# A change to a kernel

A Trainium2 kernel in Tile. Each change is traced through the code before it is run; then its result is given, and at the end why.

## The inputs

From the reference program:

~~~python
D_MODEL = 1024
BATCH = 1
SEQ = 512
DEPTH = 2
N_Q_HEADS = 8
N_KV_HEADS = 2
HEAD_DIM = 64
Q_GROUP = N_Q_HEADS // N_KV_HEADS
WINDOW = 128
BLOCK = 128
ROPE_THETA = 500000.0
ROT_DIM = HEAD_DIM // 4
ATTN_WIDTH = N_Q_HEADS * HEAD_DIM
KV_WIDTH = N_KV_HEADS * HEAD_DIM
NEG_INF = -1e30
CONV_WIDTH = D_MODEL // 2
CONV_K = 3
SSM_WIDTH = D_MODEL // 2
SSM_GROUP = 16
SSM_GROUPS = SSM_WIDTH // SSM_GROUP
SSM_STATE = 64
DT_MIN = 1e-3
DT_MAX = 1e-1
N_BRANCH = 3
GATE_WIDTH = N_BRANCH * D_MODEL
FFN_HIDDEN = -(-8 * D_MODEL // (3 * 256)) * 256
NORM_EPS = 1e-6
IN_SIZES = (ATTN_WIDTH, KV_WIDTH, KV_WIDTH, CONV_WIDTH, CONV_WIDTH, CONV_WIDTH, SSM_WIDTH, GATE_WIDTH)
IN_COLS = sum(IN_SIZES)
IN_SPLITS = tuple(int(v) for v in np.cumsum(IN_SIZES)[:-1])
DEPTH_2 = 1
ROPE_THETA_2 = 10000.0
EPS = 1e-6
ATTN_SCALE = HEAD_DIM ** -0.5
Q_BLOCK = 128
DSA_HEADS = 8
DSA_Q_RANK = 256
DSA_KV_RANK = 128
IDX_HEADS = 8
IDX_DIM = 64
DSA_TOPK_MAX = 256
NSA_HEADS = 8
CMP_BLOCK = 32
def setup_inputs(seed=0):
    out = dict(first_inputs(seed))
    for name, value in second_inputs(seed + 1).items():
        if name != "x":
            out[name + "_2"] = value
    return out
def setup_inputs(seed=0):
    import zlib
    import numpy as np
    out = dict(_drawn_inputs(seed))
    spreads = {}
    factors = {'b_gate': 5.421,
     'attn_sinks': 5.668,
     'ssm_a_re': 8.0,
     'ssm_b_re': 3.407,
     'ssm_b_im': 3.439,
     'ssm_c_re': 3.399,
     'ssm_c_im': 3.379,
     'ssm_log_dt': 2.7,
     'norm1_g_2': 3.794,
     'dsa_cq_g_2': 5.085,
     'dsa_ckv_g_2': 8.0,
     'idx_k_ln_g_2': 5.493,
     'idx_k_ln_b_2': 6.147,
     'dsa_qn_g_2': 8.0,
     'dsa_kn_g_2': 8.0,
     'nsa_cmp_pe_2': 8.0,
     'nsa_qn_g_2': 8.0,
     'nsa_kn_g_2': 8.0,
     'norm2_g_2': 8.0,
     'mem_norm_g_2': 8.0,
     'xq_norm_g_2': 8.0,
     'xk_norm_g_2': 8.0,
     'norm3_g_2': 9.64}
    for name, (base, spread) in spreads.items():
        noise = np.random.default_rng([zlib.crc32(name.encode()), seed]).standard_normal(out[name].shape)
        drawn = base * np.exp(spread * noise) if base else spread * noise
        out[name] = __import__('jax').numpy.asarray(drawn.astype(out[name].dtype))
    for name, factor in factors.items():
        out[name] = (out[name] * factor).astype(out[name].dtype)
    return out
~~~

## The kernel

This version passes the check below. Parts that the changes do not touch are left out, as marked.

~~~python
import math
from collections import deque
from contextlib import ExitStack
import numpy as np
import concourse.bass as bass
import concourse.tile as tile
from concourse import mybir
from concourse._compat import with_exitstack
FT = mybir.dt.float32
FR = mybir.dt.float32r
BF = mybir.dt.bfloat16
I32 = mybir.dt.int32
# ... lines 13 to 29 left out
def _head_pair_cols(n_heads, d, perm=None):
    p = np.arange(d) if perm is None else perm
# ... lines 32 to 34 left out
def _vec_layout():
# ... lines 36 to 61 left out
    for nm in ("dqn", "dkn", "nqn", "nk1", "nk2"):
# ... lines 63 to 71 left out
def _cst_layout():
# ... lines 73 to 75 left out
    for name, n in (("ident", 128), ("mask1", 256), ("maskc", 128), ("valid", 4), ("stack", 128),
                    ("ones2", 2), ("half2", 2), ("crope", 256)):
# ... lines 78 to 81 left out
def _constants():
# ... lines 83 to 99 left out
    put("half2", (np.arange(128)[:, None] // 64 == np.arange(2)[None, :]).astype(f))
# ... lines 101 to 114 left out
    C = np.concatenate([cos[:16], cos[:16], cos[16:], cos[16:]])
    S = np.concatenate([-sin[:16], sin[:16], -sin[16:], sin[16:]])
    rope[2] = np.concatenate([C, C])
    rope[3] = np.concatenate([S, S])
# ... lines 119 to 124 left out
def _host_pack(x, ins):
# ... lines 126 to 159 left out
    for nm, a in (("dqn", g["dsa_qn_g_2"][0]), ("dkn", g["dsa_kn_g_2"][0]), ("nqn", g["nsa_qn_g_2"][0]),
# ... lines 161 to 199 left out
    m["kc", 2] = kv[:, 0, 0].reshape(D, 128)
    m["vc", 2] = kv[:, 0, 1].reshape(D, 128)
# ... lines 202 to 206 left out
    m["uq", 2] = g["w_dsa_uq_2"][0][:, hd]
    m["iq", 2] = g["w_idx_q_2"][0][:, hd]
# ... lines 209 to 220 left out
    arrays = {
        "xT": x.reshape(L, D).T.reshape(8, 128, L),
        "vec": vec, "cst": c, "rope": rope,
        "sb": np.stack([np.stack([g[n][i].reshape(16, 2, 64, 16).transpose(1, 2, 0, 3).reshape(128, 256)
# ... lines 225 to 231 left out
def _pack_weights(specs, mats, n):
    out = np.zeros((n, 128, 1024), np.float32)
    for i, sp in enumerate(specs):
        for j, (key, k, c) in enumerate(sp):
            out[i, :, j * 128:(j + 1) * 128] = mats[key][k * 128:(k + 1) * 128, c * 128:(c + 1) * 128]
    return out
class _Net:
    RAW, HI, AHEAD = 3, 3, 2
    def __init__(self, ctx, tc, T, nch):
# ... lines 241 to 243 left out
        self.big = P("slots", bufs=1)
        self.wp = P("weights", bufs=1)
        self.cp = P("consts", bufs=1)
        self.sp = P("small", bufs=8)
        self.ps = P("psum", bufs=1, space=PSUM)
        self.dr = P("dram", bufs=1, space=DRAM)
# ... lines 250 to 258 left out
        self.ws = 0
        self.raw, self.hi = {}, {}
# ... lines 261 to 270 left out
    def rel(self, *ss):
        for s in ss:
            if isinstance(s, (list, tuple)):
                self.rel(*s)
            else:
                (self.free_r if s.dtype == FR else self.free_f).append(s)
    def mm(self, name="mm"):
        t = self.ps.tile([128, 512], FT, tag="mm", bufs=4, name=name)
        return t
    def sa(self, name="sa"):
        t = self.ps.tile([128, 512], FT, tag="sa", bufs=2, name=name)
        return t
    def sb(self, name="sb"):
        t = self.ps.tile([128, 512], FT, tag="sb", bufs=2, name=name)
        return t
    def small(self, n=8, dt=FT, tag="st", bufs=4):
        n8 = -(-n // 8) * 8
        t = self.sp.tile([128, n8], dt, tag=f"{tag}{n8}", bufs=bufs, name=tag)
        t = t[:, :n]
        return t
# ... lines 291 to 299 left out
    def _dma_(self):
        i = self.wd
        t = self.wp.tile([128, 1024], FT, tag="raw", bufs=self.RAW, name="raw")
# ... lines 303 to 305 left out
        self.raw[i] = t
        self.wd += 1
    def _split_(self):
        i = self.ws
        h = self.wp.tile([128, 1024], FR, tag="hi", bufs=self.HI, name="hi")
        lo = self.wp.tile([128, 1024], FR, tag="lo", bufs=self.HI, name="lo")
# ... lines 312 to 317 left out
        self.hi[i] = (h, lo)
        self.ws += 1
    def wnext(self, spec):
        i = self.wi
        self.specs.append(list(spec))
        while self.ws <= min(i + self.AHEAD - 1, self.nch - 1):
            while self.wd <= self.ws:
                self._dma()
            self._split()
        while self.wd <= min(self.ws + self.RAW - 1, self.nch - 1):
# ... lines 328 to 333 left out
    def presplit(self, n):
        while self.ws < min(n, self.nch, self.HI - 1):
            self._split_()
    def tick(self):
        for s in list(self.sides):
            try:
                next(s)
            except StopIteration:
                self.sides.remove(s)
    def side(self, g):
        self.sides.append(g)
        return g
    def run(self, g):
        for _ in g:
            self.tick()
    def drain(self, *gs):
        while any(g in self.sides for g in gs):
            self.tick()
    def prod(self, key, K, ms, rhs, evac, outer=True, kk=None, N=512):
        nc = self.nc
        ks = list(range(K)) if kk is None else list(kk)
        ms = list(ms)
        seq = []
        if outer:
            f = ms[:4]
            seq += [(k, m) for k in ks for m in f]
            ms = ms[4:]
        seq += [(k, m) for m in ms for k in ks]
        ps = {}
        for c0 in range(0, len(seq), 8):
            ch = seq[c0:c0 + 8]
            h, l = self.wnext([(self._key(key, m), k, self._col(key, m)) for k, m in ch])
            for j, (k, m) in enumerate(ch):
                first, last = k == ks[0], k == ks[-1]
                if first:
                    ps[m] = self.mm()
                rh, rl = rhs[k]
                wh, wl = h[:, j * 128:(j + 1) * 128], l[:, j * 128:(j + 1) * 128]
                p = ps[m][:, :N]
                nc.tensor.matmul(p, wh, rh, start=first, stop=False)
                nc.tensor.matmul(p, wh, rl, start=False, stop=False)
                nc.tensor.matmul(p, wl, rh, start=False, stop=last)
                if last:
                    evac(m, ps.pop(m))
            yield
    @staticmethod
    def _key(key, m):
        return key(m)[0] if callable(key) else key
    @staticmethod
    def _col(key, m):
        return key(m)[1] if callable(key) else m
    def split(self, src, g=None):
        nc = self.nc
        h, l = self.rslot(), self.rslot()
        nc.scalar.activation(h, src, AF.Copy, scale=1.0 if g is None else g)
        if g is None:
# ... lines 390 to 393 left out
    def v(self, name, i=0, n=1):
        s, _ = _vec_layout()[name]
# ... lines 396 to 399 left out
    def rsqrt(self, out, ps, n, scale, eps, p=128):
        nc = self.nc
        bufs = 2 if n <= 8 else 1
        a, y, t = [self.small(n, tag=g, bufs=bufs) for g in ("ra", "ry", "rt")]
        ii = self.small(n, I32, tag="ri", bufs=bufs)
        a, y, t, ii = a[:p], y[:p], t[:p], ii[:p]
        V = nc.vector
        V.tensor_scalar(a, ps, scale, eps, op0=OP.mult, op1=OP.add)
        V.tensor_scalar(ii, a.bitcast(I32), 1, None, op0=OP.logical_shift_right)
# ... lines 409 to 413 left out
    def few(self, out, lhs, rhs, start=True, stop=True):
        for c in range(0, 128, 32):
            self.nc.tensor.matmul(out[c:c + 32], lhs[:, c:c + 32], rhs, start=start, stop=stop,
                                  skip_group_check=True)
    def tok_sums(self, ps, src, nblk=4):
        for b in range(nblk):
            self.few(ps(b), src[:, b * 128:(b + 1) * 128], self.ones1)
    def bcast(self, r, out, psum, nblk=4, width=None):
        for b in range(nblk):
            self.nc.tensor.transpose(psum[:, b * 128:(b + 1) * 128], r(b), self.ident)
        if out is not None:
            self.nc.scalar.activation(out[:, :nblk * 128], psum[:, :nblk * 128], AF.Copy)
    def heads_back(self, src, t, dst):
        ps = self.sa("pt")
# ... lines 428 to 441 left out
    def norm_add(self, st, m, x, g, pool=False):
        nc = self.nc
        st["xg"][m] = self.split(x, g)
# ... lines 445 to 452 left out
    def norm_fin(self, st):
        st["rs"] = self.slot()
        yield
        ps = self.sb("nsum")
        self.tok_sums(lambda b: ps[:, b:b + 1], st["acc"])
        self.rel(st["acc"])
        r = self.small(4, tag="rs")
# ... lines 460 to 462 left out
        ps = self.sb("nb")
        self.bcast(lambda b: r[:, b:b + 1].to_broadcast([128, 128]), st["rs"], ps)
    def new_norm(self):
        return {"xg": [None] * 8}
def _gen_mix(N, i, X, st, st2, tab=None):
    nc, tc = N.nc, N.tc
    fin = N.side(N.norm_fin(st))
    next(fin)
    if tab is not None:
        N.side(tab)
    RS = st["rs"]
    xg = st["xg"]
    V, A, PE = nc.vector, nc.scalar, nc.tensor
# ... lines 476 to 485 left out
    g = N.prod(("u", i), 8, range(4), xg, ev_u)
    for _ in range(3):
        next(g)
        N.tick()
    N.drain(fin)
    N.run(g)
    C, S = N.slot(), N.slot()
    nc.sync.dma_start(C, N.T["rope"][0])
    nc.sync.dma_start(S, N.T["rope"][1])
    swap = [(p + 8 if p < 8 else p - 8 if p < 16 else p) for p in range(32)]
    qT, kv = [None] * 4, {}
    def rope(ps):
        r, s = N.slot(), N.slot()
        V.tensor_tensor(r, ps, RS, op=OP.mult)
        V.stream_shuffle(s, r, swap)
        V.tensor_tensor(r, r, C, op=OP.mult)
        V.tensor_tensor(s, s, S, op=OP.mult)
        V.tensor_tensor(r, r, s, op=OP.add)
        N.rel(s)
        return r
    def ev_kv(m, ps):
        if m == 0:
            kv["k"] = rope(ps)
        elif m == 1:
            vc = N.slot()
            V.tensor_tensor(vc, ps, RS, op=OP.mult)
            kv["vc"] = vc
        else:
            qT[m - 2] = rope(ps)
    ssm_side = N.side(_gen_ssm(N, i, Ud, Yd, Kd, out))
    N.run(N.prod(lambda m: ((("k", i), 0), (("v", i), 0))[m] if m < 2 else (("q", i), m - 2),
                 8, range(6), xg, ev_kv, outer=False))
    N.rel(C, S)
    att = N.side(_gen_attn1(N, i, qT, kv, out))
# ... lines 520 to 525 left out
        V.tensor_tensor(t, ps, RS, op=OP.mult)
# ... lines 527 to 542 left out
    N.run(N.prod(lambda k: ((("cc", "cx", "cb")[k % 3], i), k // 3), 8, range(12), xg, ev_c, outer=False))
    hb = N.small(24, tag="hb", bufs=2)
    V.tensor_scalar(hb, N.v(f"b_gate{i}", 0, 24), 0.5, None, op0=OP.mult)
    merged = [None] * 8
    def branch(b, key, y, last=None):
        Y = y
        for m0 in range(0, 8, 2):
# ... lines 550 to 555 left out
            def ev_y(m, ps):
                z = gt.pop(m)
                if merged[m] is None:
# ... lines 559 to 564 left out
                if last is not None and m >= 6:
                    last(m)
            yield from N.prod(("g%d" % b, i), 8, (m0, m0 + 1), xg, ev_g, outer=False)
            if last is not None and m0 == 6:
                N.rel(st["xg"])
                for m in range(6):
                    last(m)
            yield from N.prod((key, i), 4, (m0, m0 + 1), Y, ev_y, outer=False)
    N.run(branch(1, "co", yc))
    N.rel(yc)
    N.drain(att)
    N.run(branch(0, "ao", out["o"]))
    N.rel(out["o"])
    N.drain(ssm_side)
# ... lines 579 to 589 left out
        A.activation(t, ps, AF.Tanh, scale=0.5)
        V.scalar_tensor_tensor(t, t, 1.0, ys[m], op0=OP.add, op1=OP.mult)
        h, l = N.rslot(), N.rslot()
        A.activation(h, t, AF.Copy, scale=0.5)
        V.scalar_tensor_tensor(l, t, 0.5, h.bitcast(FT), op0=OP.mult, op1=OP.subtract)
        yg[m] = (h, l)
        N.rel(t, ys[m])
    N.run(N.prod(("glu", i), 4, range(4), ysp, ev_glu))
# ... lines 598 to 602 left out
    N.run(branch(2, "so", yg, fin_m))
    N.rel(yg, RS)
    def ev_mix(m, ps):
        V.scalar_tensor_tensor(X[m], ps, 0.5, X[m], op0=OP.mult, op1=OP.add)
        N.norm_add(st2, m, X[m], N.v(f"norm_ffn{i}", m))
    N.run(N.prod(("mix", i), 8, range(8), mg, ev_mix))
    N.rel(mg)
def _gen_attn1(N, i, qT, kv, out):
    nc = N.nc
    V, A, PE = nc.vector, nc.scalar, nc.tensor
    yield
    ps = N.sa("vt")
    vt = N.slot()
    for b in range(4):
        PE.transpose(ps[:, b * 128:(b + 1) * 128], kv["vc"][:, b * 128:(b + 1) * 128], N.ident)
    A.activation(vt, ps, AF.Copy)
    N.rel(kv["vc"])
    k = kv["k"]
    yield
    out["o"] = [(N.rslot(), N.rslot()) for _ in range(4)]
    def probs(n, P):
        off = 128 if n == 0 else 0
        den = N.small(32, tag="dn", bufs=2)
        for u in range(2):
            pp = [N.mm("s1").rearrange("p (h k) -> p h k", h=2) for h in range(2)]
            for w in range(2):
                for h in range(2):
                    hs = slice(64 * h, 64 * h + 64)
                    PE.matmul(pp[h][:, w, off:], qT[2 * u + w][hs, n * 128:(n + 1) * 128],
                              k[hs, n * 128 - 128 + off:(n + 1) * 128], start=True, stop=True)
            for h, ps in enumerate(pp):
                j = 4 * h + 2 * u
                q = N.small(8, tag="at")
# ... lines 636 to 658 left out
    def values(n, P):
        o = N.sb("ot")
        T = {}
        bs = [1] if n == 0 else [0, 1]
        for s in range(len(bs) + 1):
            if s < len(bs):
                for h in range(2):
                    pt = N.sa("pt")
# ... lines 667 to 682 left out
    for n in range(5):
        P = {}
        a = probs(n, P) if n < 4 else iter(())
        b = iter(()) if prev is None else values(n - 1, prev)
        while True:
            more = [next(g, 1) for g in (a, b)]
# ... lines 689 to 693 left out
def _ssm_tables(N, i):
    nc = N.nc
    V = nc.vector
# ... lines 697 to 704 left out
    def ts(a, s1, s2=None, op0=OP.mult, op1=None, out=None, dt=FT):
        o = new(dt) if out is None else out
        if s2 is None:
# ... lines 708 to 711 left out
    def tt(a, b, op, out=None):
        o = new() if out is None else out
        V.tensor_tensor(o, a, b, op=op)
        return o
    def stt(a, s, b, op0, op1, out=None):
        o = new() if out is None else out
        V.scalar_tensor_tensor(o, a, s, b, op0=op0, op1=op1)
# ... lines 719 to 731 left out
    def sincos(x):
# ... lines 733 to 737 left out
        r2 = tt(r, r, OP.mult)
        s = ts(r2, 2.755731922398589e-06)
        for k in (-1.984126984126984e-04, 8.333333333333333e-03, -1.6666666666666666e-01):
            stt(s, k, r2, OP.add, OP.mult, out=s)
        stt(s, 1.0, r, OP.add, OP.mult, out=s)
        c = ts(r2, -2.755731922398589e-07)
        for k in (2.48015873015873e-05, -1.388888888888889e-03, 4.1666666666666664e-02, -0.5):
            stt(c, k, r2, OP.add, OP.mult, out=c)
# ... lines 746 to 788 left out
        V.tensor_tensor(t1, xr, yr, op=OP.mult)
        V.tensor_tensor(t2, xi, yi, op=OP.mult)
        V.tensor_tensor(orr, t1, t2, op=OP.subtract)
        V.tensor_tensor(t1, xr, yi, op=OP.mult)
        V.tensor_tensor(t2, xi, yr, op=OP.mult)
        V.tensor_tensor(oi, t1, t2, op=OP.add)
# ... lines 795 to 803 left out
    nc.sync.dma_start(Br[:, :256], N.T["sb"][i, 0])
    nc.sync.dma_start(Bi[:, :256], N.T["sb"][i, 1])
# ... lines 806 to 814 left out
    for z, b in enumerate((BBr, BBi)):
        t = N.cp.tile([128, 16, 2, 16], FT, tag=f"bbz{z}", name="bbz")
        nc.gpsimd.memset(t, 0.0)
        for h in range(2):
            hs = slice(64 * h, 64 * h + 64)
            V.tensor_copy(t[hs, :, h], v3(b)[hs])
# ... lines 821 to 830 left out
    for _ in range(3):
# ... lines 832 to 846 left out
        hr, hi = Wr[:, :, h:h + 1], Wi[:, :, h:h + 1]
# ... lines 848 to 859 left out
    N.ssm_t[i] = T
def _gen_ssm(N, i, Ud, Yd, Kd, out):
    nc = N.nc
    V, A, PE, G = nc.vector, nc.scalar, nc.tensor, nc.gpsimd
# ... lines 864 to 872 left out
    for r in range(4):
# ... lines 874 to 884 left out
        V.tensor_tensor(v4(Xr), pw(PWr, 1), b3(BBr), op=OP.mult)
        V.tensor_tensor(v4(t1), pw(PWi, 1), b3(BBi), op=OP.mult)
        V.tensor_tensor(Xr, Xr, t1, op=OP.subtract)
        V.tensor_tensor(v4(Xi), pw(PWr, 1), b3(BBi), op=OP.mult)
        V.tensor_tensor(v4(t1), pw(PWi, 1), b3(BBr), op=OP.mult)
        V.tensor_tensor(Xi, Xi, t1, op=OP.add)
        yield
        BL = []
        for X in (Xr, Xi):
            ps = N.sb("bl")
# ... lines 895 to 902 left out
        ps = N.sb("v")
# ... lines 904 to 914 left out
        V.tensor_tensor(z2(ta), p2, wb(Wr), op=OP.mult)
        V.tensor_tensor(z2(tb), p2, wb(Wi), op=OP.mult)
# ... lines 917 to 923 left out
        V.tensor_tensor_scan(tb, rb, ta, 0.0, op0=OP.mult, op1=OP.add)
        V.tensor_tensor(z2(ta), z2(tb), wb(Wr), op=OP.mult)
        V.tensor_tensor(z2(rb), z2(tb), wb(Wi), op=OP.mult)
        av, bv = [q.rearrange("p (z a k) -> p z a k", z=2, a=4) for q in (ta, rb)]
        Ss = [N.slot(), N.slot()]
        for z in range(2):
            G.memset(Ss[z], 0.0)
            sv = Ss[z].rearrange("p (a h k) -> p a h k", a=4, h=2)
            for h in range(2):
                hs = slice(64 * h, 64 * h + 64)
                V.tensor_tensor(sv[hs, :, h, 1:], av[hs, z, :, :63], bv[hs, 1 - z, :, :63],
# ... lines 935 to 938 left out
        V.tensor_tensor(v4(CLr), pw(PWr, 0), c3(Cr), op=OP.mult)
        V.tensor_tensor(v4(t1), pw(PWi, 0), c3(Ci), op=OP.mult)
        V.tensor_tensor(CLr, CLr, t1, op=OP.subtract)
        V.tensor_tensor(v4(CLi), pw(PWr, 0), c3(Ci), op=OP.mult)
        V.tensor_tensor(v4(t1), pw(PWi, 0), c3(Cr), op=OP.mult)
# ... lines 944 to 948 left out
        ps = N.sb("k")
        for a in range(4):
            for z, CL in enumerate((CLr, CLi)):
# ... lines 952 to 966 left out
        ps = N.sb("y")
# ... lines 968 to 970 left out
        for a in range(4):
            c = slice(a * 128, (a + 1) * 128)
            for z, CL in enumerate((CLr, CLi)):
# ... lines 974 to 988 left out
def _gen_ffn(N, i, X, st, st2, g_next, norm_add):
    nc = N.nc
    V, A = nc.vector, nc.scalar
    fin = N.side(N.norm_fin(st))
    next(fin)
    RS, xg = st["rs"], st["xg"]
    parts = [range(0, 8), range(8, 16), range(16, 22)]
    for p, js in enumerate(parts):
# ... lines 997 to 1011 left out
        g = N.prod(lambda k: ((("gt", "up")[k % 2], i), k // 2), 8, ks, xg, ev, outer=(p == 0))
        if p == 0:
            for _ in range(3):
                next(g)
                N.tick()
            N.drain(fin)
        N.run(g)
        if p == len(parts) - 1:
            N.rel(st["xg"], RS)
# ... lines 1021 to 1025 left out
        N.run(N.prod(("fo", i), None, range(8), R, ev_o, kk=js))
        N.rel([a[j] for j in js])
def _gen_att2(N, X, st, st2, gg, mem=None):
    nc = N.nc
    V, A, PE, G = nc.vector, nc.scalar, nc.tensor, nc.gpsimd
    xg = st["xg"]
    half2 = N.c("half2")
# ... lines 1033 to 1035 left out
    rcq, rkv, rki = rows[:, 12:16], rows[:, 16:20], rows[:, 20:24]
    r2 = rows[:, 24:32]
    S1 = N.slot()
# ... lines 1039 to 1041 left out
    def norms():
        yield
        ps = N.sb("nsum")
        for k, key in enumerate(("acc", "acc2")):
            N.tok_sums(lambda b: ps[:, 4 * k + b:4 * k + b + 1], st[key])
            N.rel(st[key])
        s2, r1 = N.small(4, tag="sq", bufs=2), N.small(4, tag="r1", bufs=2)
        N.rsqrt(rf, ps[:, 0:4], 4, 1.0 / D, EPS)
        V.tensor_tensor(s2, ps[:, 4:8], rf, op=OP.mult)
        V.tensor_tensor(s2, s2, rf, op=OP.mult)
        N.rsqrt(r1, s2, 4, 1.0 / D, EPS)
        V.tensor_tensor(s1, rf, r1, op=OP.mult)
        V.tensor_tensor(s1q, s1, s1, op=OP.mult)
        yield
        ps = N.sb("nb")
        N.bcast(lambda b: s1[:, b:b + 1].to_broadcast([128, 128]), S1, ps)
# ... lines 1058 to 1061 left out
    def residual():
# ... lines 1063 to 1065 left out
        ps = N.sb("nb")
# ... lines 1067 to 1073 left out
    C, S = N.slot(), N.slot()
    nc.sync.dma_start(C, N.T["rope"][2])
    nc.sync.dma_start(S, N.T["rope"][3])
    swap = [(p + 16) % 32 for p in range(32)]
    def rope(src, g=None):
        q, s = N.slot(), N.slot()
        V.stream_shuffle(s, src, swap)
        if g is None:
            V.tensor_tensor(q, src, C, op=OP.mult)
            V.tensor_tensor(s, s, S, op=OP.mult)
        else:
            V.scalar_tensor_tensor(q, src, N.v(g), C, op0=OP.mult, op1=OP.mult)
            V.scalar_tensor_tensor(s, s, N.v(g + "s"), S, op0=OP.mult, op1=OP.mult)
        V.tensor_tensor(q, q, s, op=OP.add)
# ... lines 1088 to 1097 left out
    lat = {}
    def ev_lat(m, ps):
        if m == 3:
            lat["kx"] = N.slot()
            A.activation(lat["kx"][:96], ps[:96], AF.Copy)
        else:
            lat["sq", m] = square(ps)
            lat[m] = N.split(ps, N.v("cq_g", m) if m < 2 else N.v("ckv_g"))
    def latents():
        kx = lat["kx"]
        ps = N.sb("ls")
        for b in range(4):
            c = slice(b * 128, (b + 1) * 128)
            N.few(ps[:, b:b + 1], lat["sq", 0][:, c], ones1, stop=False)
            N.few(ps[:, b:b + 1], lat["sq", 1][:, c], ones1, start=False)
            N.few(ps[:, 4 + b:5 + b], lat["sq", 2][:, c], ones1)
        N.rel([lat["sq", m] for m in range(3)])
        kt = N.sb("kt")
        for b in range(4):
            PE.transpose(kt[:, b * 96:(b + 1) * 96], kx[:96, b * 128:(b + 1) * 128], N.ident[:96, :96])
        N.rel(kx)
        yield
        kt = v4(kt[:, :384])
        d, q = N.slot(), N.slot()
        dv, qv = v4(d[:, :256]), v4(q[:, :256])
        m4, a = N.small(8, tag="mu", bufs=2), N.small(12, tag="la", bufs=2)
        V.tensor_reduce(m4[:, 0:4], kt[:, :, 0:64], axis=AX.X, op=OP.add)
        V.tensor_scalar(m4[:, 4:8], m4[:, 0:4], 1.0 / 64, None, op0=OP.mult)
        V.tensor_tensor(dv, kt[:, :, 0:64], b4(m4[:, 4:8], 64), op=OP.subtract)
        tk = N.keep([128, 4, 32], FT, "gates", "bbi")
        V.tensor_tensor(tk, kt[:, :, 64:96], b4(s1, 32), op=OP.mult)
        A.activation(q[:, :256], d[:, :256], AF.Square)
        V.scalar_tensor_tensor(a[:, 0:4], ps[:, 0:4], 1.0 / 256, s1q, op0=OP.mult, op1=OP.mult)
        V.scalar_tensor_tensor(a[:, 4:8], ps[:, 4:8], 1.0 / 128, s1q, op0=OP.mult, op1=OP.mult)
        V.tensor_reduce(m4[:, 0:4], qv, axis=AX.X, op=OP.add)
        V.scalar_tensor_tensor(a[:, 8:12], m4[:, 0:4], 1.0 / 64, s1q, op0=OP.mult, op1=OP.mult)
        r = rows[:, 12:24]
        N.rsqrt(r, a, 12, 1.0, EPS)
        r3 = r.rearrange("p (k b) -> p k b", k=3)
        V.tensor_tensor(r3, r3, s1[:, None, :].to_broadcast([128, 3, 4]), op=OP.mult)
        V.tensor_tensor(r2[:, 0:4], rcq, rcq, op=OP.mult)
        V.tensor_tensor(r2[:, 4:8], rkv, rkv, op=OP.mult)
        V.tensor_tensor(q.rearrange("p (b h c) -> p b h c", b=4, h=2),
                        dv[:, :, None, :].to_broadcast([128, 4, 2, 64]),
                        rki[:, :, None, None].to_broadcast([128, 4, 2, 64]), op=OP.mult)
        V.scalar_tensor_tensor(tk[:, :, 0:8], tk[:, :, 0:8], 512.0 ** -0.5, b4(rcq, 8), op0=OP.mult, op1=OP.mult)
        A.activation(tk[:, :, 8:32], tk[:, :, 8:32], AF.Tanh, scale=0.5)
        V.tensor_scalar(tk[:, :, 8:32], tk[:, :, 8:32], 1.0, 0.5, op0=OP.add, op1=OP.mult)
        lat["tok"] = tk
        yield
        ps = N.sb("kb")
        for b in range(4):
            PE.transpose(ps[:, b * 128:(b + 1) * 128], q[:, b * 128:(b + 1) * 128], N.ident)
        A.activation(d, ps, AF.Identity, bias=N.v("ln_b"), scale=N.v("ln_g"))
        N.rel(q)
        lat["ki"] = rope(d)
        N.rel(d)
    qn, qd, qi = [None] * 4, [None] * 4, [None] * 4
    rqn = N.keep([128, 4, 4, 2], FT, "rqn")
    rqd = N.keep([128, 4, 4, 2], FT, "rqd")
# ... lines 1158 to 1168 stand in the diff
        V.scalar_tensor_tensor(v(a), v(src), 1.0 / div, bc(rowq), op0=OP.mult, op1=OP.mult)
        N.rsqrt(out, a, n, 1.0, EPS)
        V.scalar_tensor_tensor(v(out), v(out), mul, bc(row), op0=OP.mult, op1=OP.mult)
    def ev_q(key, dst, rr, g, row, rowq):
        def ev(m, ps):
            x, sq = fetch(ps), square(ps)
            dst[m] = rope(x, g)
            N.rel(x)
            head_sums(key, m, sq)
            if m == 3:
                fold(rr.rearrange("p b t h -> p (b t h)"), hs_ps.pop(key)[:, :32], 32, 64, row, rowq, -0.125)
        return ev
    def ev_qi(m, ps):
        x = fetch(ps)
        qi[m] = rope(x)
        N.rel(x)
    kk, vt = {}, {}
    krow = N.keep([128, 16], FT, "krow")
    def ev_k(m, ps):
        x, sq = fetch(ps), square(ps)
        kk[m] = rope(x, ("nk1", "nk2")[m])
        N.rel(x)
        head_sums("k", m, sq, 2)
        if m == 1:
            N.side(k_norm())
    def k_norm():
        fold(krow, hs_ps.pop("k")[:, :16], 16, 64, s1, s1q, 1.0)
        yield
        for m in range(2):
            ps = N.sb("kb")
            rv = krow.rearrange("p (b k h) -> p b k h", k=2, h=2)
            for b in range(4):
                for h in range(2):
                    PE.matmul(ps[64 * h:64 * h + 64, b * 128:(b + 1) * 128],
                              rv[:, b, m, h:h + 1].to_broadcast([128, 64]), N.ident, start=True, stop=True,
                              skip_group_check=True)
            V.tensor_tensor(kk[m], kk[m], ps, op=OP.mult)
            yield
    def values():
        ps = [N.mm("vv"), N.mm("vv")]
        for c in range(2):
            h, l = N.wnext([((nm, 2), k, 0) for k in range(4 * c, 4 * c + 4) for nm in ("vs", "vw")])
            for j in range(4):
                k = 4 * c + j
                wh, wl = h[:, j * 256:(j + 1) * 256], l[:, j * 256:(j + 1) * 256]
                for b in range(4):
                    xh, xl = [q[:, b * 128:(b + 1) * 128] for q in xg[k]]
# ... lines 1216 to 1226 left out
    def latent_kv():
        h, l = N.wnext([(("ukv", 2), 0, 0)])
        ch, cl = lat[2]
        ps = N.mm("uk")
        for b in range(4):
            c = slice(b * 128, (b + 1) * 128)
            PE.matmul(ps[:, c], ch[:, c], h[:, :128], start=True, stop=False, skip_group_check=True)
            PE.matmul(ps[:, c], cl[:, c], h[:, :128], start=False, stop=False, skip_group_check=True)
            PE.matmul(ps[:, c], ch[:, c], l[:, :128], start=False, stop=True, skip_group_check=True)
        N.rel(lat[2])
        t, q = N.slot(), N.slot()
        p4 = v4(ps)
        A.activation(v4(t[:, 256:]), p4[:, :, 0:64], AF.Square)
        V.tensor_tensor(v4(t[:, :256]), p4[:, :, 64:], b4(rkv, 64), op=OP.mult)
        vt["d"] = t
        a = N.small(8, tag="kd", bufs=2)
        V.tensor_reduce(a[:, 0:4], v4(t[:, 256:]), axis=AX.X, op=OP.add)
        V.scalar_tensor_tensor(a[:, 4:8], a[:, 0:4], 1.0 / 64, r2[:, 4:8], op0=OP.mult, op1=OP.mult)
        N.rsqrt(a[:, 0:4], a[:, 4:8], 4, 1.0, EPS)
        V.tensor_tensor(a[:, 0:4], a[:, 0:4], rkv, op=OP.mult)
        V.tensor_tensor(q.rearrange("p (b h c) -> p b h c", b=4, h=2),
                        p4[:, :, None, 0:64].to_broadcast([128, 4, 2, 64]),
                        a[:, 0:4][:, :, None, None].to_broadcast([128, 4, 2, 64]), op=OP.mult)
        yield
        ps = N.sb("kb")
        for b in range(4):
            PE.transpose(ps[:, b * 128:(b + 1) * 128], q[:, b * 128:(b + 1) * 128], N.ident)
        kk["d"] = rope(ps, "dkn")
        N.rel(q)
    cmp = {}
    vbm = N.keep([128, 1024], FT, "vbm", "wi")
    maskw = vbm[:, 512:768].bitcast(BF)
    G.memset(maskw[:, :384], 0.0)
    V.tensor_copy(maskw[:, 384:], N.c("mask1")[:, 128:])
    def load_cmp(z):
        ws = []
        for c in range(4):
            w = N.slot()
            for h in range(2):
                nc.sync.dma_start(w[64 * h:64 * h + 64], N.T["wcmp"][z, :, c])
            ws.append(w)
        return ws
    def ev_cmp(m, ps):
        raw = N.slot()
        V.tensor_tensor(raw, ps, S1, op=OP.mult)
        s, _ = _vec_layout()["pe"]
        kp = [N.slot(), N.slot()]
        for a in range(2):
            pe = N.vec[:, s + m * 32 + a * 16:s + m * 32 + a * 16 + 16][:, None, :].to_broadcast([128, 32, 16])
            V.tensor_tensor(kp[a].rearrange("p (n b) -> p n b", b=16), raw.rearrange("p (n b) -> p n b", b=16), pe,
                            op=OP.add)
        N.rel(raw)
        cmp["kp", m] = kp
    def compress(z, ws):
        kp = cmp.pop(("kp", z))
        ps = [N.sa("cmp"), N.sa("cmp")]
        for c in range(8):
            for j in range(4):
                a, b = divmod(4 * c + j, 16)
                n = 32 - a
                w = ws[c // 2][:, ((c % 2) * 4 + j) * 64:((c % 2) * 4 + j) * 64 + 64]
                for h in range(2):
                    hs = slice(64 * h, 64 * h + 64)
                    lhs = kp[a][hs].rearrange("p (n b) -> p n b", b=16)[:, a:, b]
                    PE.matmul(ps[h][32 * j:32 * j + n, :64], lhs, w[hs], start=(c == 0), stop=(c == 7),
                              skip_group_check=True)
            if c % 2:
                yield
        part = N.slot()
        for h in range(2):
            A.activation(part[:, 64 * h:64 * h + 64], ps[h][:, :64], AF.Copy)
        N.rel(kp, ws)
        yield
        ps = N.sb("cs")
        PE.matmul(ps[:, :128], N.c("stack"), part[:, :128], start=True, stop=True)
        if z == 1:
            vb = vbm[:, :512].rearrange("p (h t d) -> p h t d", h=2, t=4)
            G.memset(vb, 0.0)
            for t in range(4):
                r = slice(32 * t, 32 * t + 32)
                A.activation(vb[r, :, t, :], ps[r, :128].rearrange("p (h d) -> p h d", h=2), AF.Copy)
            cmp["v"] = vb
            N.rel(part)
            return
        k = part[:, 128:256]
        A.activation(k, ps[:, :128], AF.Copy)
        sm = N.small(4, tag="cm", bufs=2)
        for h in range(2):
            A.activation(part[:, 256 + 64 * h:320 + 64 * h], k[:, 64 * h:64 * h + 64], AF.Square,
                         accum_out=sm[:, h:h + 1])
        N.rsqrt(sm[:, 2:4], sm[:, 0:2], 2, 1.0 / 64, EPS)
        for h in range(2):
            V.scalar_tensor_tensor(k[:, 64 * h:64 * h + 64], k[:, 64 * h:64 * h + 64], sm[:, 2 + h:3 + h],
                                   N.v("nk0", 64 * h, 64), op0=OP.mult, op1=OP.mult)
        kv = k.rearrange("p (g a i) -> p g a i", a=2, i=16)
        sw = part[:, 256:384]
        sv = sw.rearrange("p (g a i) -> p g a i", a=2, i=16)
        cr = N.c("crope")
        cv = cr[:, 128:].rearrange("p (g a i) -> p g a i", a=2, i=16)
        V.tensor_tensor(sv[:, :, 0], kv[:, :, 1], cv[:, :, 0], op=OP.mult)
        V.tensor_tensor(sv[:, :, 1], kv[:, :, 0], cv[:, :, 1], op=OP.mult)
        V.tensor_tensor(k, k, cr[:, :128], op=OP.mult)
        V.tensor_tensor(k, k, sw, op=OP.add)
        yield
        ps = N.sb("ct")
        PE.transpose(ps[:, :32], k[:32], N.ident[:32, :32])
        kc = N.keep([128, 32], FT, "kc")
        A.activation(kc, ps[:, :32], AF.Copy)
        N.rel(part)
        cmp["k"] = kc
# ... lines 1337 to 1339 left out
    def index():
        tk = lat["tok"]
        V.tensor_copy(bias[:, 0, :128], N.mask1[:, 128:])
        for n in range(1, 4):
            w = (n + 1) * 128
            for t in range(4):
                ps = [N.mm("ix"), N.mm("ix")]
                for h in range(2):
                    hs = slice(64 * h, 64 * h + 64)
                    PE.matmul(ps[h][:, :w], qi[t][hs, n * 128:(n + 1) * 128], lat["ki"][hs, :w], start=True, stop=True)
                for h in range(2):
                    r = N.slot()
                    A.activation(r[:, :w], ps[h][:, :w], AF.Relu)
                    hd = 2 * t + h
                    if hd == 0:
                        acc[n] = N.slot()
                        V.tensor_scalar(acc[n][:, :w], r[:, :w], tk[:, n, 0:1], None, op0=OP.mult)
                    else:
                        V.scalar_tensor_tensor(acc[n][:, :w], r[:, :w], tk[:, n, hd:hd + 1], acc[n][:, :w],
                                               op0=OP.mult, op1=OP.add)
                    N.rel(r)
                yield
            V.tensor_tensor(acc[n][:, w - 128:w], acc[n][:, w - 128:w], N.c("mask1")[:, 128:], op=OP.add)
        N.rel(qi, lat["ki"])
    def choose():
        for n in range(1, 4):
            a, w = acc[n], (n + 1) * 128
            m8 = N.keep([128, 8], FT, "m8")
            for r in range(16):
                V.max(m8, a[:, :w])
                V.match_replace(a[:, :w], m8, a[:, :w], -3.0e38)
                yield
            V.tensor_scalar(bias[:, n, :w], a[:, :w], -2.0e38, NEG, op0=OP.is_gt, op1=OP.mult)
            sel.add(n)
            N.rel(a)
            yield
    def attend(units, q, k_of, v_of, rr, mask, done, nbr):
        P, PT, OT, den = {}, {}, {}, {}
        ns = len(units)
        for s in range(ns + 2):
            if s < ns:
# ... lines 1381 to 1384 left out
                for h in range(2):
                    hs = slice(64 * h, 64 * h + 64)
                    PE.matmul(ps[h][:, :w], q[t][hs, n * 128:(n + 1) * 128], k_of[br][hs, :w], start=True, stop=True)
            if 1 <= s <= ns:
                n1, _, _ = units[s - 1]
                w1 = (n1 + 1) * 128
                PT[s - 1] = []
                for h, p in enumerate(P.pop(s - 1)):
                    pt = N.sa("pt")
# ... lines 1394 to 1402 left out
            if s >= 2:
                n2, br2, t2 = units[s - 2]
                if t2 == 0:
                    OT[n2, br2] = N.sb("ot")
                o = OT[n2, br2]
                for h, T in enumerate(PT.pop(s - 2)):
# ... lines 1409 to 1414 left out
            if s < ns:
                if t == 0:
                    den[n, br] = N.small(16, tag="dn", bufs=3)
                f = N.small(8, tag="sm", bufs=4)
# ... lines 1419 to 1425 left out
                for h, p in enumerate(P[s]):
# ... lines 1427 to 1442 left out
    gate = lambda n, br: lat["tok"][:, n, 8:32].rearrange("p (h r) -> p h r", r=3)[:, :, br]
    def compressed():
        for n in range(4):
            pp = [N.mm("c0"), N.mm("c1")]
            for t in range(4):
                for h in range(2):
                    hs = slice(64 * h, 64 * h + 64)
                    N.few(pp[h][:, t * 32:t * 32 + 32], qn[t][hs, n * 128:(n + 1) * 128], cmp["k"][hs])
            p, q = N.slot(), N.small(24, tag="cp", bufs=2)
            for h in range(2):
                pv = p[:, h * 128:h * 128 + 128].rearrange("p (t k) -> p t k", t=4)
                V.scalar_tensor_tensor(pv, pp[h][:, :128].rearrange("p (t k) -> p t k", t=4), -1.0,
                                       rqn[:, n, :, h:h + 1].to_broadcast([128, 4, 32]), op0=OP.mult, op1=OP.mult)
            yield
            p3 = p[:, :256].rearrange("p (a k) -> p a k", a=8)
            s0 = _cst_layout()["maskc"][0] + n * 32
            V.tensor_tensor(p3, p3, N.cst[:, s0:s0 + 32][:, None, :].to_broadcast([128, 8, 32]), op=OP.add)
            V.tensor_reduce(q[:, 0:8], p3, axis=AX.X, op=OP.max)
            V.tensor_tensor(p3, p3, q[:, 0:8][:, :, None].to_broadcast([128, 8, 32]), op=OP.subtract)
            A.activation(p[:, :256], p[:, :256], AF.Exp)
            yield
            V.tensor_reduce(q[:, 8:16], p3, axis=AX.X, op=OP.add)
            V.reciprocal(q[:, 16:24], q[:, 8:16])
            s0 = _cst_layout()["valid"][0] + n
            V.scalar_tensor_tensor(q[:, 16:24], q[:, 16:24], N.cst[:, s0:s0 + 1], gate(n, 0), op0=OP.mult, op1=OP.mult)
            ps = N.sb("cpt")
            for h in range(2):
                PE.transpose(ps[:, h * 128:h * 128 + 128], p[:, h * 128:h * 128 + 128], N.ident)
            A.activation(p[:, 256:], ps[:, :256], AF.Copy)
            yield
            ps = N.sb("oc")
            for h in range(2):
                PE.matmul(ps[:, h * 256:h * 256 + 256], p[:, 256 + h * 128:384 + h * 128],
                          cmp["v"][:, h].rearrange("p t d -> p (t d)"), start=True, stop=True, skip_group_check=True)
            N.rel(p)
            put(n, ps, q[:, 16:24])
            yield
    def nsa_done(n, br, o, q):
        V.reciprocal(q[:, 8:16], q[:, 0:8])
        V.tensor_tensor(q[:, 8:16], q[:, 8:16], gate(n, 1 + br), op=OP.mult)
        put(n, o, q[:, 8:16])
    def dsa_done(n, br, o, q):
        V.reciprocal(q[:, 8:16], q[:, 0:8])
        Od[n] = N.slot()
        V.tensor_tensor(h8(Od[n]), h8(o), q[:, 8:16][:, :, None].to_broadcast([128, 8, 64]), op=OP.mult)
    def turn(src, k0):
        for t in range(4):
            O[k0 + t] = (N.rslot(), N.rslot())
            N.heads_back(src, t, O[k0 + t])
            yield
        N.rel([src[n] for n in range(4)])
    nsd = N.side(norms())
    g = N.prod(lambda m: ((("cq", 2), 0), (("cq", 2), 1), (("ckv", 2), 0), (("kx2", 2), 0))[m], 8, range(4), xg, ev_lat)
    for _ in range(3):
        next(g)
        N.tick()
    N.run(g)
# ... lines 1500 to 1539 stand in the diff
        yield from turn(Os, 4)
        yield from residual()
        yield from N.prod(("wo", 2), None, range(8), O, ev_o1, kk=(4, 5, 6, 7), outer=False)
    def ev_o1(m, ps):
        V.tensor_tensor(X[m], ps, X[m], op=OP.add)
    fill = half_out()
    def ahead(n):
        while n not in sel:
            next(ch)
        return bias[:, n, :(n + 1) * 128]
    for _ in attend([(n, 0, t) for n in range(4) for t in range(4)], qd, [kk["d"]],
                    lambda br, b, h: vt["d"][:, b * 64:b * 64 + 64], rqd, ahead, dsa_done, 1):
        for _ in range(2):
            next(ch, None)
        for _ in range(1):
            next(fill, None)
    N.rel(qd, kk["d"], vt["d"])
    N.run(fill)
    N.drain(*list(N.sides))
    def ev_o(m, ps):
        V.tensor_tensor(X[m], ps, X[m], op=OP.add)
        N.norm_add(st2, m, X[m], N.v("norm2", m))
    for _ in turn(Od, 0):
        pass
    N.run(N.prod(("wo", 2), None, range(8), O, ev_o, kk=(0, 1, 2, 3)))
    N.rel([O[k] for k in range(8)])
def _gen_memkv(N, M):
    nc = N.nc
    V, A, PE = nc.vector, nc.scalar, nc.tensor
    raw = []
    for m in range(4):
        s = N.slot()
        for j in range(2):
            nc.sync.dma_start(s[:, j * 256:(j + 1) * 256], N.T["memT"][2 * m + j])
        raw.append(s)
    yield
    mp, hold = [], []
    acc = N.slot()
    for m in range(8):
        if m % 2 == 0:
            hold.append((N.rslot(), N.rslot()))
        c = slice((m % 2) * 256, (m % 2) * 256 + 256)
# ... lines 1582 to 1585 left out
        V.scalar_tensor_tensor(l, x, g, h.bitcast(FT), op0=OP.mult, op1=OP.subtract)
# ... lines 1587 to 1595 left out
    ps = N.sb("ms")
    N.tok_sums(lambda b: ps[:, b:b + 1], acc, nblk=2)
    N.rel(acc)
    rm = N.small(4, tag="rm", bufs=2)
# ... lines 1600 to 1603 left out
    gq = N.small(1, tag="gq", bufs=2)
# ... lines 1605 to 1607 left out
    sm = N.small(16, tag="xr", bufs=2)
    def ev_k(m, ps):
        sq = N.slot()
        A.activation(sq[:, :256], ps[:, :256], AF.Square)
        A.activation(kview(m), ps[:, :256], AF.Copy)
        ps = N.sb("ks")
        N.tok_sums(lambda b: ps[:, b:b + 1], sq, nblk=2)
        N.rel(sq)
        V.tensor_tensor(sm[:, 2 * m:2 * m + 2], ps[:, :2], rq, op=OP.mult)
    yield from N.prod(("xk", 2), 8, range(4), mp, ev_k, outer=False, N=256)
# ... lines 1618 to 1621 left out
    for t in range(4):
        ps = N.sb("kb")
# ... lines 1624 to 1643 left out
def _gen_mem2(N, X, st, st2, M):
    nc = N.nc
    V, A, PE = nc.vector, nc.scalar, nc.tensor
    ks, kview, vs = M["ks"], M["kview"], M["vs"]
    xg = st["xg"]
    qs = [None] * 4
    rq = N.keep([128, 4, 4], FT, "rxq")
    fin = N.side(N.norm_fin(st))
    O = [(N.rslot(), N.rslot()) for _ in range(4)]
    def q_norm(t, q):
        sq = N.slot()
        A.activation(sq, q, AF.Square)
        yield
        ps = N.sb("qs")
        N.tok_sums(lambda b: ps[:, b:b + 1], sq)
        N.rel(sq)
        r = N.small(4, tag="qr", bufs=4)
# ... lines 1661 to 1665 left out
    def ev_q(m, ps):
        q = N.slot()
        A.activation(q, ps, AF.Copy)
        qs[m] = q
        N.side(q_norm(m, q))
    N.run(N.prod(("xq", 2), 8, range(4), xg, ev_q))
    N.rel(xg, st["rs"])
    N.drain(*list(N.sides))
# ... lines 1674 to 1676 left out
    for s in range(ns + 3):
# ... lines 1678 to 1681 left out
        if 2 <= s < ns + 2:
            p = P.pop(s - 2)
            pt = N.sa("pt")
# ... lines 1685 to 1690 left out
        if s >= 3:
            t2, n2 = units[s - 3]
            T = PT.pop(s - 3)
            if n2 == 0:
                OT[t2] = N.sa("ot")
# ... lines 1696 to 1703 left out
        if s < ns:
            f = N.small(8, tag="xm", bufs=8)
# ... lines 1706 to 1715 left out
        N.tick()
    N.rel(qs, vs[1])
    def ev_o(m, ps):
        V.tensor_tensor(X[m], ps, X[m], op=OP.add)
        N.norm_add(st2, m, X[m], N.v("norm3", m))
    N.run(N.prod(("xo", 2), 4, range(8), O, ev_o))
    N.rel(O)
def _gen_mlp2(N, X, st, out):
    nc = N.nc
    V, A = nc.vector, nc.scalar
    fin = N.side(N.norm_fin(st))
    next(fin)
    RS, xg = st["rs"], st["xg"]
    for p in range(4):
# ... lines 1730 to 1737 left out
        g = N.prod(("fi", 2), 8, js, xg, ev, outer=(p == 0))
        if p == 0:
            for _ in range(3):
                next(g)
                N.tick()
            N.drain(fin)
        N.run(g)
        if p == 3:
            N.rel(xg, RS)
# ... lines 1747 to 1750 left out
        N.run(N.prod(("f2", 2), None, range(8), a, ev_o, kk=js))
        N.rel([a[j] for j in js])
@with_exitstack
def tile_two_blocks(ctx: ExitStack, tc: tile.TileContext, T, out, nch, parts=None, dump=None):
    nc = tc.nc
    N = _Net(ctx, tc, T, nch)
    parts = parts or ("mix0", "ffn0", "mix1", "ffn1", "att2", "mem2", "mlp2")
    V, A = nc.vector, nc.scalar
    N.ssm_t = {}
    N.vec = N.keep([128, _vec_layout()["_n"][0]], FT, "vec")
    nk = _cst_layout()["_n"][0]
    N.cst = N.keep([128, -(-nk // 16) * 16], FT, "cst")[:, :nk]
    X = [N.slot() for _ in range(8)]
# ... lines 1764 to 1774 left out
    N.ident = N.c("ident")
    N.ones1 = N.c("ones2")[:, :1]
    N.mask1 = N.keep([128, 256], BF, "mask1")
    wz = N.keep([128, 512], BF, "warm", "ssmc")
    nc.gpsimd.memset(wz, 0.0)
    ps = N.mm("warm")
    for _ in range(16):
# ... lines 1782 to 1791 left out
    def norm_add2(st, m, x, _):
        st["xg"][m] = N.split(x, gg[:, m:m + 1])
        for key, g in (("acc", 1.0), ("acc2", N.v("norm_final", m))):
            if key not in st:
                st[key] = N.slot()
                A.activation(st[key], x, AF.Square, scale=g)
            else:
                q = N.slot()
                A.activation(q, x, AF.Square, scale=g)
                V.tensor_tensor(st[key], st[key], q, op=OP.add)
# ... lines 1802 to 1807 left out
    if parts[0] in ("mix0", "mix1"):
        tab = _ssm_tables(N, int(parts[0][3]))
        with tc.high_priority(offset=-600):
            next(tab)
    V.tensor_tensor(gg, N.v("norm_final", 0, 8), N.v("norm1", 0, 8), op=OP.mult)
    V.tensor_copy(N.mask1, N.c("mask1"))
    for i in range(DEPTH):
# ... lines 1815 to 1819 left out
        if f"ffn{i}" in parts:
            st2 = N.new_norm()
            if i + 1 < DEPTH and f"mix{i + 1}" in parts:
                N.side(_ssm_tables(N, i + 1))
            if i + 1 < DEPTH:
                _gen_ffn(N, i, X, st, st2, lambda m: N.v(f"norm_mix{i + 1}", m), N.norm_add)
                N.drain(*N.sides)
# ... lines 1827 to 1829 left out
    if "att2" in parts:
        st2 = N.new_norm()
        M = {}
        mem = _gen_memkv(N, M) if "mem2" in parts else None
        _gen_att2(N, X, st, st2, gg, mem)
        st = st2
    if "mem2" in parts:
        st2 = N.new_norm()
        if "att2" not in parts:
            M = {}
            for _ in _gen_memkv(N, M):
# ... lines 1841 to 1852 left out
def kernel(**inputs):
# ... lines 1854 to 1856 left out
    from concourse import mybir as _mybir
    from concourse.bass_utils import run_bass_kernel_spmd as _run
# ... lines 1859 to 1871 left out
~~~

## The check

Each version is built for the chip and then run in the instruction-level simulator with its race detector on. The run must end, and the outputs must be finite and agree with the reference within bounds. A version can fail by a data race, a semaphore race, a deadlock, NaN or inf, wrong values, a read of memory that it has not written, or a refusal by the build. The simulator fills memory that was never written with NaN and refuses most reads of bytes that still belong to an earlier tile. Tile gives a tile its slot at its first write; tiles of one tag take their slots in the order in which the code first writes them, while other ready work may be reordered; a deadlock over slots is found when the kernel is built. The race detector takes semaphore waits and drains, with what follows from them, as order. Queue order serves between TensorE's matmuls and transposes, except in the row-tile case below; on another engine it does not order a compute instruction's write after an earlier compute instruction's read, whatever the distance. It also counts as data races, when nothing orders them, two engines on one PSUM bank and 32-partition quadrant, reads included; two matmuls from different row tiles of one tiling mode into one bank and quadrant; and two Pool instructions in which different Q7 cores both read or both write the same 16 partitions, the cores being counted from each operand's start partition. A wait on an engine's compute instruction covers its earlier compute instructions. Most reads of SBUF or PSUM bytes last written under another tensor's name are refused, padding included.

## Change 1, to the kernel above

~~~diff
--- before.py
+++ after.py
@@ -1158,11 +1158,13 @@
     hs_ps = {}
     def head_sums(key, t, sq, k=4):
         if t == 0:
-            hs_ps[key] = N.sa("hs")
+            hs_ps[key] = N.small(8 * k, tag="hs", bufs=2)
+        ps = N.sb("hs")
         for b in range(4):
-            c = (b * k + t) * 2
-            N.few(hs_ps[key][:, c:c + 2], sq[:, b * 128:(b + 1) * 128], half2)
+            N.few(ps[:, 2 * b:2 * b + 2], sq[:, b * 128:(b + 1) * 128], half2)
         N.rel(sq)
+        V.tensor_copy(hs_ps[key].rearrange("p (b k h) -> p b k h", b=4, h=2)[:, :, t],
+                      ps[:, :8].rearrange("p (b h) -> p b h", b=4))
     def fold(out, src, n, div, row, rowq, mul):
         a = N.small(n, tag="fo", bufs=2)
         v, bc = v4, lambda x: b4(x, n // 4)
@@ -1500,40 +1502,43 @@
     N.drain(nsd)
     lt = N.side(latents())
     N.run(N.prod(("qn", 2), 8, range(4), xg, ev_q("n", qn, rqn, "nqn", s1, s1q), outer=False))
-    ws = load_cmp(0)
     N.drain(lt)
-    N.run(N.prod(lambda m: ((("kc", 2), ("vc", 2))[m], 0), 8, range(2), xg, ev_cmp, outer=False))
-    N.rel(S1)
-    cs = N.side(compress(0, ws))
-    N.run(N.prod(("iq", 2), 2, range(4), lat, ev_qi, outer=False))
-    N.drain(cs)
-    ix = N.side(index())
-    N.run(N.prod(("uq", 2), 2, range(4), lat, ev_q("d", qd, rqd, "dqn", rcq, r2[:, 0:4]), outer=False))
-    N.rel(lat[0], lat[1])
-    N.run(latent_kv())
-    ws = load_cmp(1)
     N.run(N.prod(lambda m: ((("ks", "kw")[m], 2), 0), 8, range(2), xg, ev_k, outer=False))
     N.run(values())
-    N.rel(xg, C, S)
-    N.drain(ix)
-    N.drain(N.side(compress(1, ws)))
+    N.run(N.prod(("iq", 2), 2, range(4), lat, ev_qi, outer=False))
     N.drain(*list(N.sides))
-    N.side(compressed())
-    ch = choose()
-    if mem is not None:
-        next(mem)
+    def products():
+        ws = load_cmp(0)
+        yield from N.prod(lambda m: ((("kc", "vc")[m], 2), 0), 8, range(2), xg, ev_cmp, outer=False)
+        N.rel(S1, xg)
+        yield from compress(0, ws)
+        ws = load_cmp(1)
+        yield
+        yield from compress(1, ws)
+        N.side(compressed())
+        yield from N.prod(("uq", 2), 2, range(4), lat, ev_q("d", qd, rqd, "dqn", rcq, r2[:, 0:4]), outer=False)
+        N.rel(lat[0], lat[1])
+        yield from latent_kv()
+        N.rel(C, S)
+        if mem is not None:
+            yield from mem
+    def keys():
+        for k, _ in enumerate(index()):
+            if k % 2:
+                yield
+        yield from choose()
+    ch = keys()
+    fill = products()
     units = [(n, br, t) for n in range(4) for br in range(2) for t in range(4)]
     na = attend(units, qn, [kk[0], kk[1]],
                 lambda br, b, h: vt[b // 2][:, (b % 2) * 256 + br * 128 + 64 * h:(b % 2) * 256 + br * 128 + 64 * h + 64],
                 rqn, lambda n: maskw[:, 384 - 128 * n:], nsa_done, 2)
-    for k, _ in enumerate(na):
+    for _ in na:
         N.tick()
         next(ch, None)
-        if mem is not None and k % 4 == 4 - 1:
-            next(mem, None)
-    if mem is not None:
-        for _ in mem:
-            N.tick()
+        next(fill, None)
+    for _ in fill:
+        N.tick()
     N.drain(*list(N.sides))
     N.rel(qn, kk[0], kk[1], vt[0], vt[1])
     def half_out():
~~~

### Trace

1. The hunks in order.
- `head_sums`: the long-lived `N.sa("hs")` PSUM tile becomes an SBUF `N.small(8 * k, tag="hs", bufs=2)`. Each call also takes a short `N.sb("hs")` and a `V.tensor_copy`.
- Prelude: `ks/kw`, `values()` and `iq` now run early, and the sides are drained.
- `products()`: holds `load_cmp`, the `kc/vc` product, both `compress` calls, `compressed` as a side, `uq`, `latent_kv` and `mem`.
- `keys()`: `index` at two trips per step, then `choose`.
- The attend loop advances sides, `ch` and `fill` once per step.

2. `head_sums` shapes. For k=4, `small(32)` gives tag `hs32`. The view `(b k h)` at `[:, :, t]` is [128,4,2], and the source `ps[:, :8]` is also [128,4,2]. The four calls t=0..3 fill all 32 columns before `fold` reads `[:, :32]`. For k=2, t=0..1 fill 16 columns of `hs16`. The column (b*k+t)*2+h equals the old `c = (b * k + t) * 2`. The bytes are complete and the name is the same.

3. `head_sums` PSUM. Each `few` writes four 32-partition slices with start and stop both set. The Trainium skill says that `first_mm` clears bits, not data, over bank × quadrant. Each column pair is finished by one matmul, so a later clear harms nothing. VectorE then reads the bank, and tile dependencies order that read.

4. Does the extra `sb` use deadlock with `latents()`, which keeps `ls` and `kt` over a yield? Those are both `sb` slots. The next `hs` waits for one of them. `ls` is read only by the two `scalar_tensor_tensor` lines into `a[:, 0:4]` and `a[:, 4:8]`, and `a` is a small tile with operands `ps` and `s1q`. No slot released by the waiting `few` is needed, so `ls` can be freed, even if `d` or `q` reuses the `sq` slot. The next `hs` comes only after another tick. No cycle arises here.

5. The prelude. `ev_k` needs `s1`, `s1q` and `xg`; `nsd` was drained and `xg` is not yet released. `iq` needs `lat[0]` and `lat[1]`, which are released only after `uq`. `lat["ki"]` is written in `latents`, drained before. `k_norm` is closed before attend, at the latest by `N.drain(*list(N.sides))`. The key lambda `((("kc", "vc")[m], 2), 0)` yields the same pairs as the old form.

6. Lifetimes in `products()`. `S1, xg` go after `kc/vc`, their last printed use here. `C, S` go after `latent_kv`, whose last act is `rope(ps, "dkn")`. `cmp["k"]` and `cmp["v"]` exist before `compressed` is made a side. `for _ in fill` finishes it all before the second attend reads `qd`, `kk["d"]` and `vt["d"]`. `ch` may remain unfinished, and `ahead` advances it until `n in sel`. Good in Python order.

7. `mm` tiles, 4 buffers. With `outer=False` and K=8 each chunk is one m: opened, closed and evacuated before the yield. `uq` with K=2 and 4 ms is 8 pairs, one chunk, evacuated one after another. `index` and `compressed` consume their pairs before yielding. So no `mm` tile of these parts of the filler is left half-done.

8. `sa` tiles, 2 buffers. `compress` writes `ps = [N.sa("cmp"), N.sa("cmp")]`, then yields on `if c % 2`, at c = 1, 3, 5, 7. Both buffers of the tag stay open until `A.activation(part[:, 64 * h:64 * h + 64], ps[h][:, :64], AF.Copy)`. In the old order `compress(0)` ran beside `iq`, whose `ev_qi` takes no `sa`, and it was drained before attend. Now attend runs in between and takes `pt = N.sa("pt")` for each of two heads in every step from s=1.

9. By hand. Fill step 0 does the `kc` chunk and step 1 the `vc` chunk. Step 2 releases `S1, xg`, then does c=0,1, which first-writes cmp0 and cmp1. Attend step 3 asks for two `pt` tiles, both buffers being owned. Fill step 3 does c=2,3; step 4 c=4,5; step 5 c=6,7. Fill step 6 takes `part` and copies. So attend steps 3 to 6 create 8 `pt` tiles after cmp and before the copy that frees cmp.

10. Can reordering rescue it? The matmuls of c=2..7 read only `kp` and `ws`, made earlier, so they may pass the blocked transposes. The copy, however, needs `part = N.slot()`, a recycled buffer. Its new write must follow the last recorded accesses of its former owner.

11. Who owned it last? Over steps 3 to 5, `index` takes four `r` slots per `ch` step (two t's × two heads). Attend must keep its probabilities and transposed copies somewhere; `P.pop(s - 1)` feeds the `pt` transposes. The lines that choose their buffers and release them are left out, as is the body of `slot()`.

12. If attend uses ordinary slots, either free-list discipline points the same way. Last-released-first reuses very recent buffers. First-released-first cycles through a short list: some 12 `index` allocations plus attend's own over four steps, while `qn`, `qi`, `kk`, `vt`, `acc`, `C`, `S`, `ws` and `kp` are held. A buffer whose previous user is a transpose into a blocked `pt`, or a copy out of it, is then a likely `part`.

13. The chain then closes: the `pt` first write waits for the release of cmp, cmp's release waits for the copy into `part`, `part` waits for the slot's earlier user, and that user waits for `pt`. Even an `r` slot can pass on the wait, because its Relu must follow whichever transpose read the slot before. `compress(1)` repeats the same exposure.

14. Remaining places. `compressed` now begins after several `nsa_done` calls, and `put` is not printed, so first-write against add cannot be decided. `attend` holds one `ot` in `sb` over steps; the short filler tiles wait, but its later matmuls into that `ot` take no other `sb` tile. No unordered access or illegal operand shows in the printed lines; the new copy is VectorE, PSUM to SBUF.

15. Weighing. The `sb` rework of `head_sums` is sound. The exposed place is the pair of `cmp` tiles owning the whole `sa` tag over four attend steps, with a recycled slot needed to free them. The expected first failure is a cycle over slots found at build; the doubt lies in the unprinted slot choice.

Verdict before the run: it deadlocks (chance of passing: 27 in 100).

### Result

The version deadlocked.

~~~text
DeadlockException: Deadlock detected!
Tile hi_13987 (needed by I-13989, InstActivation from kernel.py::316) is waiting for a slot of tag 'hi' (without tag= or offset=, a tile's tag is its name) of pool 'weights' (bufs=3); all of that tag's slots are held by hi_12790, hi_13389, hi_13603.
Tile raw_13991 (needed by I-13992, InstDMACopy from kernel.py::305) is waiting for a slot of tag 'raw' (without tag= or offset=, a tile's tag is its name) of pool 'weights' (bufs=3); all of that tag's slots are held by raw_12794, raw_13393, raw_13607.
Tile pt_12883 (needed by I-12884, InstMatmult from kernel.py::1397) is waiting for a slot of tag 'sa' of pool 'psum' (bufs=2); all of that tag's slots are held by cmp_12861, cmp_12862.
Tile ix_13005 (needed by I-13007, InstMatmult from kernel.py::1351) is waiting for a slot of tag 'mm' of pool 'psum' (bufs=4); all of that tag's slots are held by ix_12951, sc_12931, sc_12983, sc_12984.
If the tiles on a line above must be live at the same time, raise bufs= for their tag or give some of them another tag.
  line 1871, in kernel: with _tile.TileContext(nc) as tc:
~~~

## Trying a fix

Steps 8 to 13 found this: `pt_12883` waits for the `sa` slots of `cmp_12861` and `cmp_12862`; the `ix`, `hi` and `raw` waits likely follow. A repair must copy the pair out before the filler yields. Moving it to `mm` would only crowd `sc` and `ix`.

~~~diff
--- before.py
+++ after.py
@@ -1293,6 +1293,4 @@
                     PE.matmul(ps[h][32 * j:32 * j + n, :64], lhs, w[hs], start=(c == 0), stop=(c == 7),
                               skip_group_check=True)
-            if c % 2:
-                yield
         part = N.slot()
         for h in range(2):
~~~

Both `compress` calls now open the `cmp` pair, finish its matmuls and copy it into `part` with no attend step between, so no later `pt` write stands before their release. Each call is four filler steps shorter, so `uq`, `latent_kv` and `mem` start up to eight steps earlier. That can raise the count of live slots while `acc` is held. The unprinted `put` must also accept `compressed` after `nsa_done`. Both are moderate risks. Chance of passing: 66 in 100.

The patched version passed the check.

The pass confirms that closing the `cmp` pair within one filler step cures the fault; it was not run on a chip. The patch gives up `compress`'s spread over four attend steps per call. The cause's "must copy the pair out" is too strong: the message also offers "give some of them another tag". The printed `mm`, `sa` and `sb` tags already take all eight PSUM banks, so that would have to be one of the existing tags. That `mm` would be crowded was not run and rests partly on left-out attend lines.

## Why change 1 failed

The rule comes from the message and the check: a tile waits until a slot of its tag is released, so a filler that keeps every buffer of a tag across its yields makes the other user of the tag wait for the filler's release.

In the passing kernel `compress(0, ws)` ran beside `iq` and was drained, and `compress(1, ws)` was drained before attend, so no `pt` fell between.

On a chip. The build stops while the instructions are being ordered, so no program exists and nothing reaches a chip.

The trace in hindsight. Steps 8 and 9 decided it, and they hold.

Step 4 is wrong in "The next `hs` comes only after another tick." `run` ticks once after each chunk of the product. The first step of `latents()` leaves `ls` and `kt` open, and the next `ev_q` takes `hs` before the tick that frees them. That `hs` waits for a release written after it, but no cycle came of it: the message names no `sb` tile, and the patched version passed.

Steps 11 to 13 rested on left-out lines: the recycled slot under `part` was a guess, and the message names no tile of the `slots` pool, so that link stays likely. The doubt of step 14 about `put` is settled for the simulator, since the patched version passed with `compressed` still beginning inside the attend loop, only some filler steps earlier.

To carry over. When a generator that holds every buffer of a tag across yields is moved to run between the steps of another user of that tag, check whether its release needs anything queued behind that user's blocked tile.
